# A change to a kernel

A Trainium2 kernel in raw Bass. Each change is traced through the code before it is run; then its result is given, and at the end why.

## The inputs

From the reference program:

~~~python
D_MODEL = 1024
BATCH = 1
SEQ = 256
DEPTH = 2
MLA_HEADS = 8
QK_NOPE = 64
QK_ROPE = 32
V_HEAD = 64
Q_LORA = 256
KV_LORA = 256
ROPE_THETA = 10000.0
ATTN_BLOCK = 128
SC_GROUPS = 8
SC_WIDTH = 512
SC_K = 3
CF_GROUPS = 8
CF_WIDTH = 512
CF_K = 31
GM_GROUPS = 4
GM_WIDTH = 512
GM_CHUNK = 128
N_BRANCH = 4
FFN_HIDDEN = -(-8 * D_MODEL // (3 * 256)) * 256
N_IN = Q_LORA + KV_LORA + QK_ROPE + 3 * SC_WIDTH + 2 * CF_WIDTH + 2 * GM_WIDTH + N_BRANCH * D_MODEL
EPS = 1e-6
CHUNK = 64
N_MEM = 256
NORM_EPS = 1e-6
NEG_INF = -1e30
RWKV_HEADS = 8
RWKV_HEAD_DIM = 64
RWKV_DIM = RWKV_HEADS * RWKV_HEAD_DIM
RWKV_DECAY_RANK = 64
RWKV_A_RANK = 64
RWKV_V_RANK = 32
RWKV_GATE_RANK = 128
RWKV_LNX_EPS = 1e-5 * RWKV_HEAD_DIM
RWKV_SIZES = (RWKV_DIM, RWKV_DIM, RWKV_DIM, RWKV_DECAY_RANK, RWKV_A_RANK, RWKV_GATE_RANK)
RWKV_COLS = sum(RWKV_SIZES)
DSA_HEADS = 8
DSA_HEAD_DIM = 64
DSA_DIM = DSA_HEADS * DSA_HEAD_DIM
IDX_HEADS = 8
IDX_DIM = 64
DSA_TOPK_MAX = 256
Q_BLOCK = 128
def setup_inputs(seed=0):
    out = dict(first_inputs(seed))
    for name, value in second_inputs(seed + 1).items():
        if name != "x":
            out[name + "_2"] = value
    return out
def setup_inputs(seed=0):
    import zlib
    import numpy as np
    out = dict(_drawn_inputs(seed))
    spreads = {}
    factors = {'mla_q_norm': 7.928,
     'mla_kv_norm': 5.704,
     'cf_conv_b': 2.674,
     'cf_ln_b': 4.345,
     'gm_ln_b': 3.812,
     'gm_bs': 5.0,
     'gate_b': 4.464,
     'norm_mix_2': 5.937,
     'rwkv_w2_2': 25.582,
     'rwkv_a0_2': 8.0,
     'rwkv_v0_2': 3.642,
     'rwkv_kk_2': 64.0,
     'rwkv_ka_2': 8.0,
     'rwkv_lnx_g_2': 64.0,
     'rwkv_lnx_b_2': 64.0,
     'dsa_q_norm_2': 55.007,
     'dsa_k_norm_2': 58.519,
     'idx_k_norm_2': 50.946,
     'norm_mem_2': 34.821,
     'mem_tok_norm_2': 31.7,
     'mem_q_norm_2': 33.262,
     'mem_k_norm_2': 33.202,
     'norm_ffn_2': 37.293,
     'moe_bias_2': 58.528,
     'rwkv_w0_2': 3.644}
    for name, (base, spread) in spreads.items():
        noise = np.random.default_rng([zlib.crc32(name.encode()), seed]).standard_normal(out[name].shape)
        drawn = base * np.exp(spread * noise) if base else spread * noise
        out[name] = jnp.asarray(drawn.astype(out[name].dtype))
    for name, factor in factors.items():
        out[name] = (out[name] * factor).astype(out[name].dtype)
    return out
~~~

## The kernel

This version passes the check below. Parts that the changes do not touch are left out, as marked.

~~~python
import numpy as np
from contextlib import ExitStack
import concourse.bass as bass
from concourse import mybir
S = 256
F32 = mybir.dt.float32
F32R = mybir.dt.float32r
I32 = mybir.dt.int32
U32 = mybir.dt.uint32
ALU = mybir.AluOpType
ACT = mybir.ActivationFunctionType
AXX = mybir.AxisListType.X
MUL, ADD, SUB, MAX, MIN = ALU.mult, ALU.add, ALU.subtract, ALU.max, ALU.min
# ... lines 14 to 24 left out
    off, at = {}, 0
    for l in range(2):
        for key, _, n in VECS1 + VECS2:
# ... lines 28 to 31 left out
class Step:
    def __init__(self, kind):
        self.kind = kind
class Space:
    def __init__(self, v, i, free):
        self.v, self.i, self.free, self.out = v, i, free, "held"
# ... lines 38 to 40 left out
    def take(self):
        n = len(self.views)
        i = next(j % n for j in range(self.i, self.i + n) if self.now[j % n] is None or self.now[j % n].out != "held")
        self.i = (i + 1) % n
        self.now[i] = Space(self.views[i], i, self.now[i].out if self.now[i] else None)
        return self.now[i]
# ... lines 47 to 49 left out
    def next(self, name, inc=1):
        if name not in self.sem:
            self.sem[name] = self.ctx.enter_context(self.nc.semaphore(name))
            self.count[name] = 0
        self.count[name] += inc
        return self.sem[name], self.count[name]
# ... lines 56 to 58 left out
    def wait_ge(self, *signals):
        for sem, value in flat(signals):
            if self.seen.get(sem.name, 0) < value:
                self.e.wait_ge(sem, value)
                self.seen[sem.name] = value
# ... lines 64 to 77 left out
    at, turns = list(at), 0
# ... lines 79 to 83 left out
        gens.sort(key=lambda a: a[2])
# ... lines 85 to 107 left out
    for _ in g:
# ... lines 109 to 126 left out
def build(nc, ctx, ins, out):
    P = Signals(nc, ctx)
# ... lines 129 to 131 left out
    SLOT, NRAW, NSPL, AHEAD, AHEAD_TILE = 1024, 4, 4, 2, 4
# ... lines 133 to 135 left out
    X = sb("X", 2048)
# ... lines 137 to 141 left out
    SC = sb("SC", 6 * 512)
# ... lines 143 to 153 left out
    Scr = Ring([SC[:, i * 512:(i + 1) * 512] for i in range(6)])
# ... lines 155 to 167 left out
    def pair(ap):
        return ap.rearrange("p (t s) -> p t s", s=S)
    def row(ap):
        return ap.rearrange("p t s -> p (t s)")
    x3 = pair(X[:, :])
    h2 = [pair(t[:, :]) for t in (HH, HL)]
    def vec(key, l, i=0, n=1):
        o = VO[key, l] + i
        return VEC[:, o:o + n]
# ... lines 177 to 192 left out
    def bc(ap, n):
        return ap.unsqueeze(1).broadcast_to([ap.shape[0], n, ap.shape[-1]])
    def kcols(split):
        return lambda k: (split[0][:, k, :], split[1][:, k, :])
    def step(kind):
        st = Step(kind)
        steps.append(st)
        return st
    def bank(ring):
        b = ring.take()
        b.ps = b.v
        b.full = None
        return b
    def a_bank(full=True):
        b = bank(Ab)
        b.at = b.i + 4
# ... lines 209 to 211 left out
    def emptied(b):
        b.out = P.next(f"ps{b.at}_out")
        return b.out
    units, marks = [], [0]
    class Slots:
# ... lines 217 to 224 left out
        def take(self):
            self.i = (self.i + 1) % len(self.slots)
            return self.i, self.slots[self.i]
    def used_by(hi, lo, free):
        a = Step("use")
        a.hi, a.lo, a.free = hi, lo, free
# ... lines 231 to 234 left out
    def unit_of(src, m, n, rows=None):
# ... lines 236 to 238 left out
        f, raw = raws.take()
        _, split = splits.take()
        u.raw_after, u.split_after, raw.last, split.last = raw.last, split.last, u, u
        u.raw = P.next(f"w_raw{f}" if rows is None else f"w_rows{f}", 16)
        u.hi = P.next("w_hi")
        u.lo = P.next("w_lo")
        u.free = None
# ... lines 246 to 257 left out
        p.mark = P.next("gemm")
        u.free = p.mark
        return p
    def gemm(kind, banks, kt, rhs, rdy, fields, ending=False, closing=False):
        wide = SLOT // (kt * 128) if kt <= 4 else 1
        for n, blocks in enumerate(banks):
            st = step("gemm")
            st.kind = kind
            st.bk = bank(Gb)
            st.bk.at = st.bk.i
            st.kt, st.rhs, st.rdy, st.n = kt, rhs, rdy, n
            st.pieces, held = [], None
            for t, (arr, b) in enumerate(blocks):
                for k0, k1 in chunks(kt):
                    b0 = b - b % wide
                    key = (id(arr), b0, k0)
                    if held is None or held[0] != key:
                        held = (key, unit(arr, b0, wide, k0, k1))
                    st.pieces.append(piece(held[1], (b - b0) * kt * 128, t, k0, k1))
            if closing:
                st.split_to = held[1].i + 1 + min(AHEAD, len(banks) - 1 - n)
            else:
                st.split_to = held[1].i + 1 + AHEAD + (ending and n == len(banks) - 1)
            st.bk.full = st.pieces[-1].mark
            fields(n, st)
            if st.bk.out == "held" and kind != "gelu":
                emptied(st.bk)
            yield
    def pairs(arr, b0, nb):
        return [[(arr, b) for b in range(i, min(i + 2, b0 + nb))] for i in range(b0, b0 + nb, 2)]
    def split(dst, src, rdy, fac=1.0):
        st = step("split")
        st.dst, st.src, st.rdy, st.fac = dst, src, rdy, fac
        st.hi, st.lo = P.next("sp_hi"), P.next("sp_lo")
        return [st.hi, st.lo]
    def sums(src, nt, fold=True):
        o = Step("sums")
        o.src, o.nt, o.bk, o.wait, o.end = src, nt, a_bank(full=False), [], None
        o.seen, o.total, o.fold = 0, None, fold
# ... lines 297 to 305 stand in the diff
            n = o.seen
            o.seen += 1
            if not o.fold:
                sums_part(o, sq, n == 0, n == o.nt // 2 - 1)
# ... lines 310 to 319 stand in the diff
    def sums_pair(o, t0, rdy, keep=1):
        st = step("square")
        st.sc, st.src, st.t0, st.rdy = Scr.take(), o.src[:, t0:t0 + 2, :], t0, rdy
        st.done = P.next("square")
        o.wait.append(st)
        sums_pe(o, keep)
    def mean_rs(src, nt, scale, eps, rdy, final=1.0, o=None):
# ... lines 327 to 334 left out
        st = mean(o, scale, eps, final)
        yield
        return spread(st)
    def mean(o, scale, eps, final=1.0):
        st = step("mean")
        st.o, st.scale, st.eps, st.final, st.sc = o, scale, eps, final, Scr.take()
        emptied(o.bk)
        st.rs = P.next("rs")
        return st
    def spread(mn):
        st = step("spread")
        st.bk, st.sc, st.rdy = a_bank(), mn.sc, mn.rs
        mn.sc.out = st.bk.full
        return st.bk
    def head_rs(kind, src, nt, scale, eps, rdy, fields, heads=2, floor=None):
        w = heads
        bk = a_bank(full=False)
        for t0 in range(0, nt, 2):
# ... lines 353 to 359 left out
        hr.bk, hr.sums, hr.sc, hr.n = bk, st.done, Scr.take(), nt * 2 * w
        hr.scale, hr.eps, hr.floor = scale, eps, floor
# ... lines 362 to 364 left out
        done = []
        for t0 in range(0, nt, 2):
# ... lines 367 to 370 left out
        hr.sc.out = st.bk.full
        return done
    def rmsnorm(src, nt, gkey, l, dst, rdy, war=None, o=None):
        bk = yield from mean_rs(src, nt, 1.0 / (128 * nt), 1e-6, rdy, o=o)
# ... lines 375 to 383 left out
    x_ready = [None] * 4
# ... lines 385 to 389 left out
    def next_head():
        stage_no[0] += 1
        if stage_no[0] < len(HEADS):
            off = HEADS[stage_no[0]][2]
            xg[0] = h2 if off is None else big2(off, 8, S)
            xg_rdy.clear()
    def x_parts(p):
        if stage_no[0] >= len(HEADS):
# ... lines 398 to 412 stand in the diff
        sums_pair(x_sums[0], 2 * p, x_ready[p], keep=4)
    class Wide:
        def __init__(self, kind, banks, rhs, rdy):
            self.kind, self.jobs = kind, []
            self.rdy, self.rhs = rdy, rhs
            for blocks in banks:
                b = bank(Gb)
                b.at = b.i
                us = [unit(arr, blk, 1, 0, 8) for arr, blk in blocks]
                self.jobs.append((b, us, [piece(u, 0, t, 0, 8) for t, u in enumerate(us)]))
                b.full = self.jobs[-1][2][-1].mark
        def part(self, k0, k1):
            for i, (b, us, pieces) in enumerate(self.jobs):
                st = step("wide")
                st.bk, st.pieces, st.k0, st.k1, st.rhs, st.rdy = b, pieces, k0, k1, self.rhs, self.rdy
# ... lines 428 to 434 stand in the diff
                st.bk = b
                then.append(fields(n, st))
                if raw is not None:
# ... lines 438 to 443 stand in the diff
        st.rsb = raw.rsb
# ... lines 445 to 451 stand in the diff
            tables = rope_tables(ins["positions"], VEC[:, NVEC - 2:NVEC - 1], (COS, SIN))
            next(tables)
            for p in range(4):
                xp = x_parts(p)
                x_squares(p)
                x_low(xp)
                if p == 1:
                    step("first_units").split_to = AHEAD
            rope[0] = finish(tables)
        raw.rhs, raw.rdy = kcols(xg[0]), dict(xg_rdy)
        w = Wide(kind, banks, raw.rhs, raw.rdy)
        for k0, k1 in zip(parts, parts[1:]):
            w.part(k0, k1)
            sums_pe(x_sums[0], 4 - k1 // 2)
        sums_pe(x_sums[0])
        mn = mean(x_sums[0], 1.0 / 1024, 1e-6)
        w.part(parts[-1], 8)
        bk = spread(mn)
        st = step("rsb")
# ... lines 471 to 479 stand in the diff
        yield
        w.part(6, 8)
        w.take_out(fields, None)
        yield
        yield from gemm(kind, banks[2:], 8, rhs, rdy, lambda n, st: fields(n + 2, st), True)
# ... lines 485 to 489 left out
    def normed_x(raw):
        toks, before = {}, None
        def parts(st):
            st.sc.out = split([d[:, st.t:st.t + 2, :] for d in h2], pair(st.sc.v), [st.done])
            toks[st.t] = toks[st.t + 1] = st.sc.out
        for t in range(0, 8, 2):
# ... lines 496 to 500 left out
            if before is not None:
                parts(before)
                yield
# ... lines 504 to 537 stand in the diff
        st.dst, st.src, st.rdy, st.queue = dst, src, rdy, queue
        st.done = P.next("ld_" + slot, 16)
        return st.done
    def take_up(dst, src, war=None):
# ... lines 542 to 544 left out
    def attention(nh, q, kk, scale, v, dst, dv, rdy, nks=(256, 256), pen=None):
        kept, turned, done = {}, {}, []
# ... lines 547 to 590 left out
    def rope_tables(pos, freq, tables):
        first = step("rope_load")
        first.sc, first.sc2 = Scr.take(), Scr.take()
        first.pos, first.freq, first.ld = pos.partition_broadcast(128), freq, P.next("ld_pos", 16)
        done = []
# ... lines 596 to 607 left out
    def block1_mix(l):
# ... lines 609 to 628 left out
        zero.CA, zero.ZS, zero.rdy = CA, ZS, list(x_ready)
# ... lines 630 to 641 left out
        raw = start("copy_rs", pairs(wa, 0, 4), to_c, POST)
# ... lines 643 to 682 left out
        def conv():
# ... lines 684 to 868 left out
        M2 = big2(13312, 8, S)
        mt = {}
        for b, (src, key, W) in enumerate(((BcS, "s", "w_o_sc"), (GUS, "g", "w_o_gm"), (CYS, "y", "w_o_cf"), (CP2, "o", "w_o_mla"))):
            gb = {"s": 1, "g": 3, "y": 2, "o": 0}[key]
            def to_m(n, st, b=b, gb=gb):
# ... lines 874 to 881 left out
                if b == 3:
                    mt[n] = split([x[:, 2 * n:2 * n + 2, :] for x in M2], M[:, 2 * n:2 * n + 2, :], st.done)
            yield from gemm("merge", pairs(ins[W][l], 0, 8), 4, kcols(src), late[key], to_m)
# ... lines 885 to 891 stand in the diff
        def to_f(j0):
            def f(n, st):
                st.sc, st.gp, st.th, st.done = Scr.take(), P.next("up_gate"), P.next("up_th"), P.next("up_rs")
                emptied(st.bk)
                rsb_read.append(st.done)
                def then():
                    step("up_rs").a = st
                    def in_parts():
                        fd[j0 + n] = split([x[:, j0 + n, :] for x in F2], st.sc.v[:, 0:S], [st.done])
                        st.sc.out = fd[j0 + n]
                    return in_parts
# ... lines 903 to 909 stand in the diff
                late.pop(0)()()
            yield
        late.pop(0)()()
        return fd
    def block1_ffn(l):
        F2 = big2(0, 22, S)
        fd = yield from first_up(ins["w_ffn_g"][l], ins["w_ffn_u"][l], 22, F2, POST)
# ... lines 917 to 923 stand in the diff
                rope[1] = finish(tables)
            yield
        residual_rms(Y, yd, 1.0, ys)
# ... lines 927 to 932 left out
    after = []
    def added(g, keep=1):
        for _ in g:
            while after:
                p = after.pop(0)
                xp = x_parts(p)
# ... lines 939 to 946 left out
    def block2_mix(l):
        w_in = ins["w_in_2"][l]
        SW = big(19744, 2176)
        rhs = kcols(h2)
        CS = big(0, 15, S)
        CP = big(12032, 15, 257)
        zero = step("zero2")
        zero.CP, zero.rdy = CP, list(x_ready)
        zero.done = P.next("zero")
# ... lines 956 to 963 left out
        def to_first(n, st):
            if n == 0:
                mixed(st, 12, 2, 64, [(CP[0:64, 12 + u, 1:257], st.bk.ps[64 * u:64 * u + 64, 0:S]) for u in range(2)])
            elif n == 1:
# ... lines 968 to 974 stand in the diff
              ld("act", "sw1", SW[0:64, 512:1024], ins["rwkv_a2_2"][l], old),
# ... lines 976 to 984 left out
        BT, KTl, BH, KH, Y = (big(12032 + 1024 * i, 4, S) for i in range(5))
# ... lines 986 to 996 left out
        def projections():
# ... lines 998 to 1019 left out
            side, parts = decays(), normed_x(raw)
# ... lines 1021 to 1031 left out
        def rwkv():
# ... lines 1033 to 1091 left out
            for blk in range(2):
# ... lines 1093 to 1098 left out
                at = (7936, 2048)[blk]
# ... lines 1100 to 1105 left out
            def banks(st, n):
                st.bks = [used_bank() for _ in range(n)]
                return [b.out for b in st.bks]
            def half(kind, g, n):
# ... lines 1110 to 1286 left out
        M2 = big2(2048, 8, S)
        mt, done = {}, {}
# ... lines 1289 to 1355 left out
        before = stage_end[0]
# ... lines 1357 to 1364 left out
        vals.bks, vals.full = [bank(Gb) for _ in range(2)], [None, None]
# ... lines 1366 to 1380 left out
        st = step("values3_out")
        st.bks, st.V, st.war = vals.bks, V, before
# ... lines 1383 to 1393 left out
        for _ in out:
# ... lines 1395 to 1409 left out
        F2 = big2(0, 22, S)
        fd = yield from first_up(ins["ffn_wg_2"][0], ins["ffn_wu_2"][0], 22, F2, ADDED)
# ... lines 1412 to 1438 left out
        st = step("identity")
        st.IDR, st.TRI, st.TRIR, st.ONESR = IDR, TRI, TRIR, ONESR
        st.rdy, st.done = [rdy, moe["ld"]], P.next("moe_ident")
# ... lines 1442 to 1445 left out
        st = step("logits")
        st.p, st.bk, st.RTs, st.rt, st.x = p, moe["lg"], RTs, moe["rt"], xg[0]
        st.rdy = [xg_rdy[2 * p], xg_rdy[2 * p + 1]]
# ... lines 1449 to 1457 left out
    def block2_moe():
        tiles = []
        sums_pe(x_sums[0])
        st = step("mean_moe")
        st.o, st.RSM, st.scale, st.eps = x_sums[0], RSM, 1.0 / 1024, 1e-6
        emptied(st.o.bk)
        st.rs = P.next("rs")
        rs = st.rs
        logits(3)
        st = step("route")
        st.bk, st.rs, st.RSM, st.BI, st.ld = moe["lg"], rs, RSM, BI, moe["ld"]
        st.LG, st.M8, st.IX, st.IXF, st.OH, st.MASK, st.EX, st.GT = LG, M8, IX, IXF, OH, MASK, EX, GT
        emptied(st.bk)
        st.d, st.ex, st.mask = P.next("rt_d"), P.next("rt_exp"), P.next("route")
        rt = st
        st = step("ranks")
        st.bk, st.MASK, st.TRIR, st.ONESR, st.RK, st.rdy = a_bank(), MASK, TRIR, ONESR, RK, [rt.mask, moe["idr"]]
        rk = emptied(st.bk)
        st = step("gates")
        st.r, st.rs, st.RSM, st.EX, st.OH, st.GT = rt, rs, RSM, EX, OH, GT
        xt_turns(1)
        st = step("ranking")
        st.RK, st.REV, st.KEY, st.K8, st.PICK, st.TMP, st.EJ, st.EK, st.ROWS, st.IDF, st.IDI, st.rdy = RK, REV, KEY, K8, PICK, TMP, EJ, EK, ROWS, IDF, IDI, rk
        st.MASK, st.RKM, st.RKS = MASK, RKM, RKS
        st.rows, st.done = P.next("moe_rows"), P.next("moe_ranks")
# ... lines 1483 to 1579 left out
        def down_expert(t):
            at = [expert_unit(t, 24 + i) for i in range(11)]
# ... lines 1582 to 1596 left out
        st = step("place_gates")
        st.TMP, st.PICK, st.RSM, st.GM, st.GT, st.done = TMP, PICK, RSM, GM, GT, P.next("moe_gates")
# ... lines 1599 to 1625 left out
    t_vec = P.next("ld_vec", 16)
# ... lines 1627 to 1637 left out
    def pe_program(e):
        E = Engine(e, own["pe"])
# ... lines 1640 to 1643 left out
        def mm(o, l, r, first=True, end=True):
# ... lines 1645 to 1647 left out
        def gemm_step(st):
# ... lines 1649 to 1652 left out
            for p in st.pieces:
                E.wait_ge(p.u.hi)
                E.wait_ge(p.u.lo)
                for k in range(p.k0, p.k1):
                    if byk:
                        E.wait_ge(st.rdy[k])
                    c = slice(p.col + (k - p.k0) * 128, p.col + (k - p.k0 + 1) * 128)
                    r = product(st.bk.ps[:, p.t * S:(p.t + 1) * S], (p.u.whi[:, c], p.u.wlo[:, c]), st.rhs(k), k == 0, k == st.kt - 1)
                r.then_inc(p.mark[0])
        def wide(st):
            E.wait_ge(st.bk.free)
            for p in st.pieces:
                E.wait_ge(p.u.hi)
                E.wait_ge(p.u.lo)
                for k in range(st.k0, st.k1):
                    E.wait_ge(st.rdy[k])
                    c = slice(k * 128, (k + 1) * 128)
                    r = product(st.bk.ps[:, p.t * S:(p.t + 1) * S], (p.u.whi[:, c], p.u.wlo[:, c]), st.rhs(k), k + p.t == 0, k == 7 and p is st.pieces[-1])
                if st.k1 == 8:
# ... lines 1672 to 1681 stand in the diff
        def spread(st):
            E.wait_ge(st.rdy)
# ... lines 1684 to 1687 left out
        def hsums(st):
            E.wait_ge(st.sq)
# ... lines 1690 to 1707 left out
        def kr_rope(st):
# ... lines 1709 to 1715 left out
        def values1(st):
            E.wait_ge(st.rdy)
            for g, (pa, pb) in enumerate(st.pieces):
# ... lines 1719 to 1721 left out
                for tb, p in enumerate((pa, pb)):
# ... lines 1723 to 1727 left out
                    r.then_inc(p.mark[0])
        def rows_of_weights(st):
            E.wait_ge(st.rdy)
            for k0, (pa, pb) in zip(st.k0s, st.pieces):
# ... lines 1732 to 1734 left out
                for tb, p in enumerate((pa, pb)):
# ... lines 1736 to 1740 left out
                    r.then_inc(p.mark[0])
# ... lines 1742 to 1823 left out
        def g_product(st):
# ... lines 1825 to 1830 left out
            for j in range(4):
                for x, b in enumerate(st.bks):
                    for c in range(2):
                        t0 = g.blk * 128 + 64 * c
# ... lines 1835 to 1837 left out
        def g_low(st):
            for g, bks in zip(st.halves, (st.bks[0:2], st.bks[2:4])):
                for b in bks:
                    E.wait_ge(b.free)
                for j in range(4):
                    for x, b in enumerate(bks):
                        for c in range(2):
                            t0 = g.blk * 128 + 64 * c
# ... lines 1846 to 1995 left out
        def tile_up(st):
# ... lines 1997 to 1999 left out
            for p in st.pieces:
# ... lines 2001 to 2006 left out
                r.then_inc(p.mark[0])
# ... lines 2008 to 2013 left out
        def tile_down(st):
            for b in st.bks:
                E.wait_ge(b.free)
            for p in st.pieces:
                E.wait_ge(p.u.hi)
                E.wait_ge(p.u.lo)
                for k, at in p.k0:
                    for m, b in enumerate(st.bks):
                        E.wait_ge(st.t.ft[k][m])
                        first, end = k == 0, k == (10, 9)[st.half]
                        r = product(b.ps[:, :], [x[:, k, :] for x in st.FT[m]], [x[:, at:at + 512] for x in (p.u.whi, p.u.wlo)], first, end)
                r.then_inc(p.mark[0])
# ... lines 2026 to 2042 left out
        for st in steps:
            if st.kind in table:
                table[st.kind](st)
    def act_program(e):
        E = Engine(e, own["act"])
        made = [0]
        def high_parts(upto):
            for u in units[made[0]:upto]:
                E.wait_ge(u.raw)
                if u.split_after is not None:
                    E.wait_ge(u.split_after.free)
                e.activation(u.whi, u.buf, ACT.Copy).then_inc(u.hi[0])
# ... lines 2055 to 2059 left out
        def split_step(st):
            E.wait_ge(st.rdy)
            e.activation(st.dst[0], st.src, ACT.Copy, scale=st.fac).then_inc(st.hi[0])
        def square(st):
            E.wait_ge(st.rdy)
# ... lines 2065 to 2072 stand in the diff
            e.activation(st.dst, st.src, ACT.Copy).then_inc(st.done[0])
        def rsb(st):
            E.wait_ge(st.war)
            E.wait_ge(st.bk.full)
            e.activation(RSB[:, :], st.bk.ps[:, 0:S], ACT.Copy).then_inc(st.bk.out[0])
        def y_out(st):
# ... lines 2079 to 2086 stand in the diff
            s = st.sc.v
            E.wait_ge(st.gp)
            e.activation(s[:, S:2 * S], s[:, 0:S], ACT.Tanh, scale=0.5).then_inc(st.th[0])
        def hsums(st):
            E.wait_ge(st.rdy)
            E.wait_ge(st.sc.free)
            e.activation(pair(st.sc.v[:, 0:st.m * S]), st.src, ACT.Square).then_inc(st.sq[0])
        def copy(st):
            E.wait_ge(st.war)
            E.wait_ge(st.bk.full)
            e.activation(st.dst, st.src, ACT.Copy).then_inc(st.bk.out[0])
        def glu(st):
            E.wait_ge(st.sc.free)
            E.wait_ge(st.bk.full)
            e.activation(st.sc.v, st.bk.ps[:, :], ACT.Tanh, scale=0.5).then_inc(st.bk.out[0])
        def q(st):
            E.wait_ge(st.bk.full)
            e.activation(st.QT[0:96, 2 * st.p:2 * st.p + 2, :], pair(st.bk.ps[0:96, :]), ACT.Copy).then_inc(st.bk.out[0])
        def values1(st):
            for tb, b in enumerate(st.bks):
                E.wait_ge(b.full)
                e.activation(st.V[:, tb, :], b.ps[:, :], ACT.Copy).then_inc(b.out[0])
        def values3_out(st):
            E.wait_ge(st.war)
            for tb, b in enumerate(st.bks):
                E.wait_ge(b.full)
                e.activation(st.V[:, tb, :], b.ps[:, :], ACT.Copy).then_inc(b.out[0])
        def scores(st):
            E.wait_ge(st.max)
            E.wait_ge(st.sc.free, st.su.free)
            for b in range(2):
                ins = e.activation(st.p3[:, b, :], pair(st.bk.ps[:, :])[:, b, :], ACT.Exp, bias=st.st.v[:, 2 + b:3 + b],
                                   scale=float(st.scale), accum_out=st.su.v[:, b:b + 1])
# ... lines 2120 to 2127 left out
        def att_turn(st):
            E.wait_ge(st.sc.free)
            E.wait_ge(st.bk.full)
            if st.nks[0] == 256:
                e.activation(st.sc.v, st.bk.ps[:, :], ACT.Copy).then_inc(st.bk.out[0])
            else:
                tp, p3 = pair(st.bk.ps[:, :]), pair(st.sc.v)
                e.activation(p3[:, 0, :], tp[:, 0, :], ACT.Copy)
                e.activation(p3[:, 1, 128:256], tp[:, 1, 128:256], ACT.Copy).then_inc(st.bk.out[0])
        def conv_z(st):
            E.wait_ge(st.sc.free)
            E.wait_ge(st.z)
            e.activation(pair(st.sc.v), st.CY[:, 2 * st.p:2 * st.p + 2, :], ACT.Tanh, scale=0.5).then_inc(st.th[0])
        def gelu(st):
# ... lines 2142 to 2144 left out
            e.activation(s, st.src, ACT.Square).then_inc(st.sq[0])
# ... lines 2146 to 2241 left out
        def g_out(st):
            for c, b in enumerate(st.bks):
                t0 = st.g.blk * 128 + 64 * c
# ... lines 2245 to 2305 left out
        for st in steps:
# ... lines 2307 to 2310 left out
    def dve_program(e):
        E = Engine(e, own["dve"])
# ... lines 2313 to 2321 left out
        def tt(o, a, b, op):
            return e.tensor_tensor(o, a, b, op)
# ... lines 2324 to 2329 left out
        def rsqrt(dst, src, scale, eps, w, done, final=1.0, floor=None, out=None):
# ... lines 2331 to 2357 left out
        def scaled_mean(src, scale, eps, w, done, root, final=1.0):
# ... lines 2359 to 2361 left out
            ts(v, src, float(scale * by), float(eps * by), MUL, ADD).then_inc(done[0])
# ... lines 2363 to 2370 left out
        def fold(st):
            E.wait_ge(st.before)
            E.wait_ge(st.sq.done)
            tt(st.sc.v, st.sc.v, st.sq.sc.v, ADD).then_inc(st.done[0])
        def mean(st):
            o = st.o
            E.wait_ge(st.sc.free)
            E.wait_ge(o.end)
            scaled_mean(o.bk.ps[:, 0:2], st.scale, st.eps, 2, o.bk.out, st.rs, final=st.final)
        def hrs(st):
            E.wait_ge(st.sc.free)
            E.wait_ge(st.sums)
            rsqrt(st.sc.v[:, 0:st.n], st.bk.ps[:, 0:st.n], st.scale, st.eps, st.n, st.rs, floor=st.floor, out=st.bk.out)
        def scaled(st):
            s3 = pair(st.sc.v)
            E.wait_ge(st.rdy, t_vec)
            E.wait_ge(st.bk.full)
            E.wait_ge(st.sc.free)
            for u in range(2):
                ins = stt(s3[:, u, :], st.src[:, st.t + u, :], st.gains[u], st.bk.ps[:, 0:S], MUL, MUL)
# ... lines 2391 to 2397 stand in the diff
            s3 = pair(st.sc.v)
            E.wait_ge(st.rdy, t_vec)
# ... lines 2400 to 2403 left out
        def copy_rs(st):
            E.wait_ge(st.rsb, st.war)
            E.wait_ge(st.bk.full)
            tt(st.dst, pair(st.bk.ps[:, :]), bc(RSB[:, :], 2), MUL).then_inc(st.bk.out[0])
        def shift_rs(st):
# ... lines 2409 to 2415 left out
        def up_gate(st):
# ... lines 2417 to 2419 left out
        def up_rs(st):
            st = st.a
            s, ps = st.sc.v, st.bk.ps
            E.wait_ge(st.gp, st.th)
            E.wait_ge(E.tick(stt(s[:, S:2 * S], s[:, S:2 * S], 1.0, s[:, 0:S], ADD, MUL)))
# ... lines 2425 to 2437 stand in the diff
            E.wait_ge(st.bk.full)
            a = E.tick(tt(kr[64:96, 0:S], kr[64:96, 0:S], COS[64:96, :], MUL))
            tt(kr[64:96, S:2 * S], ps[64:96, S:2 * S], SIN[64:96, :], MUL).then_inc(st.bk.out[0])
            E.wait_ge(a, st.bk.out)
            tt(st.KT[64:96, :, :], bc(kr[64:96, 0:S], 8), bc(kr[64:96, S:2 * S], 8), ADD).then_inc(st.done[0])
        def glu(st):
# ... lines 2444 to 2446 left out
            tt(st.dst, st.dst, pair(st.sc.v), MUL).then_inc(st.done[0])
        conv_at = {}
        def conv(st):
# ... lines 2450 to 2462 left out
        def conv_mean(st):
# ... lines 2464 to 2467 left out
            for i in range(2):
                c = st.CY[:, 2 * i:2 * i + 2, :]
                tt(c, c, bc(st.sc.v[:, 0:S], 2), SUB).then_inc(st.cen[i][0])
# ... lines 2471 to 2484 left out
        def conv_y(st):
            z = st.a.CY[:, 2 * st.a.p:2 * st.a.p + 2, :]
            E.wait_ge(st.a.z, st.a.th)
            stt(z, pair(st.a.sc.v), 1.0, z, ADD, MUL).then_inc(st.done[0])
        def q_turn(st):
# ... lines 2490 to 2494 left out
            tt(s3, pair(st.bk2.ps[64:96, :]), bc(SIN[64:96, :], 2), MUL).then_inc(st.bk2.out[0])
# ... lines 2496 to 2600 left out
        def rope_table(st):
            ang, kx, o = st.a.sc.v[:, 256:512], st.a.sc2.v[:, 0:S], st.o
            shift_, add = ((0.25, np.pi / 2), (0.0, 0.0))[st.j]
# ... lines 2604 to 2615 left out
        def shift(st):
            CP, CS, t0, m, pp = st.CP, st.CS, st.t0, st.m, st.pp
# ... lines 2618 to 2720 left out
        def heads(ps, n=8):
# ... lines 2722 to 2759 left out
        def g_out(st):
            g = st.g
            for c, b in enumerate(st.bks):
                t0 = g.blk * 128 + 64 * c
# ... lines 2764 to 2845 left out
        def route(st):
# ... lines 2847 to 2849 left out
            for b in range(2):
                ins = stt(LG[:, b, :], st.bk.ps[:, 8 * b:8 * b + 8], st.RSM[:, b:b + 1], st.BI, MUL, ADD)
                if b:
                    ins.then_inc(st.bk.out[0])
                    last = st.bk.out
                else:
                    first = E.tick(ins)
# ... lines 2857 to 2906 left out
        def place_gates(st):
# ... lines 2908 to 2913 left out
            ts(st.GM[:, :, :, 0], bc(st.RSM, 8), 0.5, None, MUL).then_inc(st.done[0])
        def choose(st):
            t = st.t
            E.wait_ge(st.rdy, st.war)
# ... lines 2918 to 2920 left out
        def gather(st):
            if st.z and not st.t.i:
                E.wait_ge(st.war)
# ... lines 2924 to 2930 left out
        def tile_value(st):
            E.wait_ge(st.t.sides, st.war)
# ... lines 2933 to 2943 left out
                    tt(st.DD[m][1], b.ps[:, :], st.DD[m][0].bitcast(F32), SUB).then_inc(b.out[0])
        table = dict(ranks=ranks, choose=choose, gather=gather, tile_gate=tile_gate, tile_value=tile_value, tile_turn=tile_turn,
# ... lines 2946 to 2952 stand in the diff
                     kk=kk, kk_norm=head_scaled, y_norm=head_scaled, gain_norm=gain_norm, rw_decay=rw_decay, rw_new_key=rw_new_key,
                     rw_receptance=rw_receptance, rw_keys=rw_keys, rw_keys_end=rw_keys_end, rw_bonus=rw_bonus, g_product=g_product, g_low=g_low,
                     g_diag=g_diag, g_double=g_double, g_merge=g_merge, g_state=g_state, g_out=g_out, state=state, y_state=y_state, y_center=y_center,
                     y_gate=y_gate, rope2=rope2, index=index, index_mask=index_mask, top8=top8, penalty=penalty, route=route)
        for st in steps:
# ... lines 2958 to 2961 left out
    def pool_program(e):
        E = Engine(e, own["pool"])
        E.wait_ge(E.tick(e.memset(RS[:, 144:192], -0.5)))
        def mean(st):
            E.wait_ge(st.o.bk.out)
            e.tensor_tensor(st.sc.v[:, 2:4], RS[:, 0:2], RS[:, 144:146], ALU.pow).then_inc(st.rs[0])
        def gm_root(st):
            E.wait_ge(st.mean)
# ... lines 2970 to 2982 left out
        for st in steps:
            if st.kind in table:
                table[st.kind](st)
        for u in units:
            if u.rows is not None:
# ... lines 2988 to 2990 left out
                e.indirect_dma_start(u.buf, None, u.src, bass.IndirectOffsetOnAxis(ap=u.rows[0], axis=0)).then_inc(u.raw[0], 16)
    def sp_program(e):
        E = Engine(e, own["sp"])
        e.dma_start(VEC[:, :], ins["vecs"]).then_inc(t_vec[0], 16)
        for i in range(4):
            e.dma_start(X[:, i * 512:(i + 1) * 512], ins["xT"][:, i * 512:(i + 1) * 512]).then_inc(t_x[i][0], 16)
        for u in units:
# ... lines 2998 to 3004 left out
            e.dma_start(u.buf.rearrange("p (m n) -> p m n", n=u.n), u.src).then_inc(u.raw[0], 16)
        for i in range(4):
            E.wait_ge(x_ready[i])
# ... lines 3008 to 3012 left out
    with nc.Block() as block:
        @block.tensor
        def _(e):
            pe_program(e)
        @block.scalar
        def _(e):
            act_program(e)
        @block.vector
        def _(e):
            dve_program(e)
        @block.gpsimd
        def _(e):
            pool_program(e)
        @block.sync
        def _(e):
# ... lines 3028 to 3063 left out
        for key, name, n in VECS1 + VECS2:
# ... lines 3065 to 3140 left out
    ins = {k: nc.dram_tensor("in_" + k, a.shape, mybir.dt.from_np(a.dtype), kind="ExternalInput").ap() for k, a in arrays.items()}
# ... lines 3142 to 3146 left out
~~~

## The check

Each version is built for the chip and then run in the instruction-level simulator with its race detector on. The run must end, and the outputs must be finite and agree with the reference within bounds. A version can fail by a data race, a semaphore race, a deadlock, NaN or inf, wrong values, a read of memory that it has not written, or a refusal by the build. The simulator fills memory that was never written with NaN and refuses most reads of bytes that still belong to an earlier tile. The race detector takes semaphore waits and drains, with what follows from them, as order. Queue order serves between TensorE's matmuls and transposes, except in the row-tile case below; on another engine it does not order a compute instruction's write after an earlier compute instruction's read, whatever the distance. It also counts as data races, when nothing orders them, two engines on one PSUM bank and 32-partition quadrant, reads included; two matmuls from different row tiles of one tiling mode into one bank and quadrant; and two Pool instructions in which different Q7 cores both read or both write the same 16 partitions, the cores being counted from each operand's start partition. A wait on an engine's compute instruction covers its earlier compute instructions. Most reads of SBUF or PSUM bytes last written under another tensor's name are refused, padding included.

## Change 1, to the kernel above

~~~diff
--- before.py
+++ after.py
@@ -297,9 +297,18 @@
         return o
     def sums_part(o, sq, first, last):
         st = step("sums")
-        st.o, st.sq, st.first, st.last = o, sq, first, last
+        st.o, st.sq, st.first, st.last, st.us, st.rdy = o, sq, first, last, (0, 1), sq.done
         o.end = st.done = P.next("sums")
         sq.sc.out = st.done
+    def sums_half(o, sq, u):
+        st = step("sums")
+        st.o, st.sq, st.first, st.last, st.us, st.rdy = o, sq, False, u == 1, (u,), sq.done
+        o.end = st.done = sq.sc.out = P.next("sums")
+    def fold_in(o, sq):
+        st = step("fold")
+        st.sc, st.sq, st.before = o.total.sc, sq, o.total.done
+        st.done = sq.sc.out = P.next("fold")
+        o.total = st
     def sums_pe(o, keep=0):
         while len(o.wait) > keep:
             sq = o.wait.pop(0)
@@ -310,10 +319,7 @@
             elif n == 0:
                 o.total = sq
             elif n < 3:
-                st = step("fold")
-                st.sc, st.sq, st.before = o.total.sc, sq, o.total.done
-                st.done = sq.sc.out = P.next("fold")
-                o.total = st
+                fold_in(o, sq)
             else:
                 sums_part(o, o.total, True, False)
                 sums_part(o, sq, False, True)
@@ -398,15 +404,17 @@
             return None
         key, l, _ = HEADS[stage_no[0]]
         st = step("x_parts")
-        st.p, st.gains, st.rdy = p, [vec(key, l, 2 * p + u) for u in range(2)], x_ready[p]
+        st.p, st.gains = p, [vec(key, l, 2 * p + u) for u in range(2)]
+        st.rdy = x_ready[p] if isinstance(x_ready[p], list) else [x_ready[p]] * 2
         st.dst = [d[:, 2 * p:2 * p + 2, :] for d in xg[0]]
         st.hi, st.lo = [P.next("xp_hi") for _ in range(2)], [P.next("xp_lo") for _ in range(2)]
         for u in range(2):
             xg_rdy[2 * p + u] = [st.hi[u], st.lo[u]]
         return st
-    def x_low(xp):
+    def x_low(xp, us=(0, 1)):
         if xp is not None:
-            step("x_low").xp = xp
+            st = step("x_low")
+            st.xp, st.us = xp, us
     def x_squares(p):
         if p == 0:
             x_sums[0] = sums(x3, 8)
@@ -428,7 +436,7 @@
                 st.split_to = us[-1].i + 1
                 if k1 == 8:
                     st.split_to = self.jobs[-1][1][-1].i + 1 + min(i + 1, AHEAD)
-        def take_out(self, fields, raw):
+        def take_out(self, fields, raw, ahead=None):
             then = []
             for n, (b, us, pieces) in enumerate(self.jobs):
                 st = step(self.kind + "_w")
@@ -438,6 +446,8 @@
                     raw_fields(st, raw)
                 elif st.bk.out == "held":
                     emptied(st.bk)
+                if n == ahead:
+                    step("first_units").split_to = self.jobs[-1][1][-1].i + 1 + 2 * AHEAD
             while then:
                 then = [g for g in [f() for f in then if f is not None] if g is not None]
     def raw_fields(st, raw):
@@ -445,7 +455,7 @@
         if st.bk.out == "held":
             emptied(st.bk)
         rsb_read.append(st.bk.out)
-    def start(kind, banks, fields, parts):
+    def start(kind, banks, fields, parts, ahead=None):
         raw = Step("raw")
         raw.key, raw.l, _ = HEADS[stage_no[0]]
         if stage_no[0] == 0:
@@ -471,9 +481,11 @@
         st.bk, st.war = bk, list(rsb_read)
         rsb_read.clear()
         raw.rsb = emptied(st.bk)
-        w.take_out(fields, raw)
+        w.take_out(fields, raw, ahead)
         next_head()
         return raw
+    def last_apart(banks):
+        return banks[:-1] + [[b] for b in banks[-1]]
     def gemm_late(kind, banks, rhs, rdy, fields):
         w = Wide(kind, banks[:2], rhs, rdy)
         w.part(0, 6)
@@ -504,34 +516,71 @@
             before = st
         parts(before)
         return toks
-    POST, ADDED = (0, 4, 6), (0, 6)
+    POST, ADDED = (0, 1, 2, 4, 6), (0, 6)
     def residual_rms(m, rdy, fac, o):
-        sums_pe(o)
         mn = mean(o, fac * fac / 1024, 1e-6, fac)
         bk = spread(mn)
-        xp = []
-        for p in range(4):
+        step("first_units").split_to = len(units) + 4
+        sc = [Scr.take() for _ in range(4)]
+        mul = []
+        def scale(t0, n, last=False):
+            st = step("res_scale")
+            h = slice(t0 % 2 * S, (t0 % 2 + n) * S)
+            st.m, st.bk, st.rdy, st.sc, st.v = m[:, t0:t0 + n, :], bk, rdy, sc[t0 // 2], pair(sc[t0 // 2].v[:, h])
+            st.x, st.n = x3[:, t0:t0 + n, :], n
+            st.scaled = emptied(bk) if last else P.next("res_scaled")
+            mul.append(st)
+        def add():
             st = step("residual")
-            st.p, st.m, st.bk, st.rdy, st.sc = p, m[:, 2 * p:2 * p + 2, :], bk, rdy, Scr.take()
-            st.scaled = emptied(bk) if p == 3 else P.next("res_scaled")
-            st.done = st.sc.out = x_ready[p] = P.next("x_sum")
-            if p == 3:
-                x_squares(p)
-            xp.append(x_parts(p))
-            if p < 3:
-                x_squares(p)
-            if p:
-                x_low(xp[p - 1])
-        x_low(xp[3])
+            st.a = mul.pop(0)
+            st.done = st.a.sc.out = P.next("x_sum")
+            return st.done
+        scale(0, 1)
+        first = add()
+        scale(1, 1)
+        x_ready[0] = [first, add()]
+        xp = [x_parts(0)]
+        x_squares(0)
+        x_low(xp[0], (0,))
+        scale(2, 2)
+        x_low(xp[0], (1,))
+        x_ready[1] = add()
+        xp.append(x_parts(1))
+        x_squares(1)
+        scale(4, 2)
+        x_low(xp[1])
+        x_ready[2] = add()
+        xp.append(x_parts(2))
+        x_squares(2)
+        scale(6, 2, True)
+        x_low(xp[2])
+        x_ready[3] = add()
+        x_squares(3)
+        x_low(x_parts(3))
     def y_out(Y, key, l, war, ys, yd):
+        last = []
         def f(n, st):
             sq = st.sq = Step("square")
-            sq.sc, sq.t0, sq.done = Scr.take(), 2 * n, P.next("square")
-            ys.wait.append(sq)
-            st.dst, st.gains, st.war = Y[:, 2 * n:2 * n + 2, :], [vec(key, l, 2 * n + u) for u in range(2)], war
+            st.t, st.w, st.at = 2 * n, 2, 0
+            if n > 2:
+                st.t, st.w, st.at = 3 + n, 1, (n - 3) * S
+                last.append(last[0] if last else Scr.take())
+                sq.sc = last[0]
+            else:
+                sq.sc = Scr.take()
+            sq.t0, sq.done = st.t, P.next("square")
+            st.dst, st.gains, st.war = Y[:, st.t:st.t + st.w, :], [vec(key, l, st.t + u) for u in range(st.w)], war
             yd.append(emptied(st.bk))
-            if n:
-                sums_pe(ys, 1)
+            if n < 3:
+                ys.wait.append(sq)
+                sums_pe(ys, 0 if n < 2 else 1)
+            elif n == 3:
+                fold_in(ys, ys.wait.pop(0))
+                sums_part(ys, ys.total, True, False)
+                last.append(sq)
+            else:
+                sums_half(ys, last[1], 0)
+                sums_half(ys, sq, 1)
         return f
     def ld(queue, slot, dst, src, rdy=None):
         st = step("load")
@@ -885,7 +934,7 @@
         Y = big(0, 8, S)
         yd, ys = [], sums(Y, 8)
         gread = list(mt.values())
-        yield from gemm_late("y_out", pairs(ins["w_out"][l], 0, 8), kcols(M2), {k: mt[k // 2] for k in range(8)}, y_out(Y, "npo", l, gread, ys, yd))
+        yield from gemm_late("y_out", last_apart(pairs(ins["w_out"][l], 0, 8)), kcols(M2), {k: mt[k // 2] for k in range(8)}, y_out(Y, "npo", l, gread, ys, yd))
         residual_rms(Y, yd, 0.5, ys)
     def first_up(Wg, Wu, nt, F2, parts):
         fd, late = {}, []
@@ -903,7 +952,7 @@
                 late.append(then)
                 return then
             return f
-        raw = start("up_gate", [[(Wg, j), (Wu, j)] for j in range(2)], to_f(0), parts)
+        raw = start("up_gate", [[(Wg, j), (Wu, j)] for j in range(2)], to_f(0), parts, 1)
         late.clear()
         for _ in rest_raw("up_gate", [[(Wg, j), (Wu, j)] for j in range(2, nt)], raw, to_f(2)):
             if len(late) > 1:
@@ -917,7 +966,7 @@
         Y = big(11264, 8, S)
         yd, ys = [], sums(Y, 8)
         tables = rope_tables(ins["positions_2"], VEC[:, NVEC - 1:NVEC], (COS2, SIN2))
-        for n, _ in enumerate(gemm("y_out", pairs(ins["w_ffn_out"][l], 0, 8), 22, kcols(F2), fd, y_out(Y, "nfo", l, None, ys, yd), True)):
+        for n, _ in enumerate(gemm("y_out", last_apart(pairs(ins["w_ffn_out"][l], 0, 8)), 22, kcols(F2), fd, y_out(Y, "nfo", l, None, ys, yd), True)):
             if l and n == 1:
                 next(tables)
             if l and n == 2:
@@ -968,7 +1017,7 @@
                 mixed(st, 14, 1, 128, [(CP[:, 14, 1:257], st.bk.ps[:, 0:S])])
             else:
                 to_p(4, st)
-        raw = start("shift_rs", [[(w_in, 12)], [(w_in, 13)], [(w_in, 4), (w_in, 5)]], to_first, ADDED if l else POST)
+        raw = start("shift_rs", [[(w_in, 12)], [(w_in, 13)], [(w_in, 4), (w_in, 5)]], to_first, ADDED if l else POST, 0)
         hd = {}
         old = stage_end[0]
         lw = [ld("act", "sw0", SW[0:64, 0:512], ins["rwkv_w2_2"][l], old),
@@ -1672,10 +1721,10 @@
                     r.then_inc(p.mark[0])
         def sums_step(st):
             o, sq = st.o, st.sq
-            E.wait_ge(sq.done)
+            E.wait_ge(st.rdy)
             E.wait_ge(o.bk.free, t_cst)
             v = pair(sq.sc.v)
-            for u in range(2):
+            for u in st.us:
                 for b in range(2):
                     r = mm(o.bk.ps[:, b:b + 1], v[:, u, b * 128:(b + 1) * 128], ONES[:, 0:1], st.first and u + b == 0, st.last and u + b == 2)
             r.then_inc(st.done[0])
@@ -2065,8 +2114,9 @@
             E.wait_ge(st.sc.free)
             e.activation(pair(st.sc.v), st.src, ACT.Square).then_inc(st.done[0])
         def x_parts(st):
-            E.wait_ge(st.rdy, t_vec)
+            E.wait_ge(t_vec)
             for u in range(2):
+                E.wait_ge(st.rdy[u])
                 e.activation(st.dst[0][:, u, :], x3[:, 2 * st.p + u, :], ACT.Copy, scale=st.gains[u]).then_inc(st.hi[u][0])
         def v_first(st):
             E.wait_ge(st.rdy)
@@ -2079,8 +2129,9 @@
             E.wait_ge(st.war, t_vec)
             E.wait_ge(st.sq.sc.free)
             E.wait_ge(st.bk.full)
-            e.activation(st.sq.sc.v, st.bk.ps[:, :], ACT.Square).then_inc(st.sq.done[0])
-            for u in range(2):
+            w = st.w * S
+            e.activation(st.sq.sc.v[:, st.at:st.at + w], st.bk.ps[:, 0:w], ACT.Square).then_inc(st.sq.done[0])
+            for u in range(st.w):
                 ins = e.activation(st.dst[:, u, :], st.bk.ps[:, u * S:(u + 1) * S], ACT.Copy, scale=st.gains[u])
             ins.then_inc(st.bk.out[0])
         def up_gate(st):
@@ -2391,7 +2442,7 @@
             ins.then_inc(st.done[0])
         def x_low(st):
             xp = st.xp
-            for u in range(2):
+            for u in st.us:
                 E.wait_ge(xp.hi[u])
                 stt(xp.dst[1][:, u, :], x3[:, 2 * xp.p + u, :], xp.gains[u], xp.dst[0][:, u, :].bitcast(F32), MUL, SUB).then_inc(xp.lo[u][0])
         def scaled_rsb(st):
@@ -2425,13 +2476,14 @@
             stt(s[:, 0:S], ps[:, S:2 * S], 0.5, s[:, S:2 * S], MUL, MUL).then_inc(st.bk.out[0])
             E.wait_ge(st.bk.out)
             tt(s[:, 0:S], s[:, 0:S], RSB[:, :], MUL).then_inc(st.done[0])
+        def res_scale(st):
+            E.wait_ge(st.rdy, st.sc.free)
+            E.wait_ge(st.bk.full)
+            tt(st.v, st.m, bc(st.bk.ps[:, 0:S], st.n), MUL).then_inc(st.scaled[0])
         def residual(st):
-            E.wait_ge(st.rdy, st.sc.free)
-            E.wait_ge(st.bk.full)
-            tt(pair(st.sc.v), st.m, bc(st.bk.ps[:, 0:S], 2), MUL).then_inc(st.scaled[0])
-            E.wait_ge(st.scaled)
-            x = x3[:, 2 * st.p:2 * st.p + 2, :]
-            tt(x, x, pair(st.sc.v), ADD).then_inc(st.done[0])
+            a = st.a
+            E.wait_ge(a.scaled)
+            tt(a.x, a.x, a.v, ADD).then_inc(st.done[0])
         def kr_rope(st):
             kr, ps = st.sc.v, st.bk.ps
             E.wait_ge(st.rope)
@@ -2946,7 +2998,7 @@
                      tile_down=tile_down, scatter=add_x_step, identity=identity, mean_moe=mean_moe, ranking=ranking, gates=gates, place_gates=place_gates,
                      split=split_step, x_low=x_low, scaled_rsb=scaled_rsb, copy_rs=copy_rs, copy_rs_w=copy_rs, shift_rs=shift_rs, shift_rs_w=shift_rs,
                      up_gate=up_gate, up_gate_w=up_gate, up_rs=up_rs,
-                     fold=fold, mean=mean, hrs=hrs, scaled=scaled, residual=residual, kr_rope=kr_rope, glu=glu, conv=conv,
+                     fold=fold, mean=mean, hrs=hrs, scaled=scaled, res_scale=res_scale, residual=residual, kr_rope=kr_rope, glu=glu, conv=conv,
                      conv_mean=conv_mean, conv_z=conv_z, conv_y=conv_y, q_turn=q_turn, scores=scores, scores_pen=scores_pen, att_out=att_out, times=times,
                      short=short, gelu=gelu, gm_gelu=gelu, gelu_end=gelu_end, gm_stats=gm_stats, gm_root=gm_root, gm_norm=gm_norm, gm_mix=gm_mix, half_bias=half_bias, merge=merge, add_x=add_x_step, add_x_w=add_x_step,
                      rope_table=rope_table, shift=shift, rw_low=rw_low, decay=decay, cumsum=cumsum, v_low=v_low, v_mix=v_mix,
~~~

### Trace

1. The hunks in order.
- `sums_part` gains `us` and `rdy`. New `sums_half` (one 256-column half) and `fold_in` (the old fold body).
- `sums_pe` calls `fold_in`.
- `x_parts` takes `rdy` as two entries; `x_low` takes `us`.
- `take_out` and `start` gain `ahead`, which adds a `first_units` step. New `last_apart`.
- `POST` becomes (0,1,2,4,6).
- `residual_rms` splits into `res_scale` and `residual`, takes four `Scr` slots at once and splits four units ahead.
- `y_out` handles five banks, the last two with one block each and sharing one `Scr` slot.
- Callers: `block1_mix`, `first_up`, `block1_ffn`, `block2_mix`.
- Engine code: `sums_step`, `x_parts`, `y_out`, `x_low`, `res_scale`, `residual`, the DVE table.

2. `last_apart` on four pairs gives (0,1),(2,3),(4,5),(6),(7). In `y_out`, n=0..2 gives t=0,2,4 with w=2. n=3 gives t=3+3=6, w=1, at=0; n=4 gives t=7, w=1, at=256. `gemm_late` passes n+2 for banks[2:], so 2,3,4 follow 0,1. All eight Y blocks are written once, and w=256 reads only `ps[:, 0:256]`, which the single piece with t=0 wrote.

3. Is the list `last` indexed rightly? n=3 appends the slot, then `sq`: [slot, sq3]. n=4 appends `last[0]`, giving [slot, sq3, slot]; `sq.sc` is the slot, and `last[1]` is still sq3. The slot stays "held" until `sums_half`, so no other take gets it between. ACT writes columns 0:256 and later 256:512 after the same `sc.free`. PE reads half 0 after sq3.done and half 1 after sq4.done.

4. Are the sums complete? n=0: `sums_pe(ys, 0)` makes sq0 the total. n=1: seen=1, folded in. n=2: keep 1, so sq2 waits. n=3: `fold_in(ys, ys.wait.pop(0))` pops sq2, then `sums_part(total, True, False)`. n=4: the two halves, the second with last=True. The wait list ends empty, so dropping `sums_pe(o)` from `residual_rms` loses nothing. `first` holds only at the total's u+b=0; column 1 then finds its bit clear and overwrites, and later matmuls add. The stop falls at u=1, b=1 (sum 2) of the last half. `o.end` is the last half's signal, which the DVE `mean` waits for.

5. PE order at n=3 and n=4: gemm 3, sums of the total, gemm 4, sums halves. The total waits for the DVE fold of sq2, which waits for ACT's square at n=2. That square precedes every later ACT wait. No cycle arises there.

6. Splitting at the last bank with kt=22 (three units a block): step n=3 covers up to `held[1].i + 1 + 2`, so the final unit is split in step n=4, before last+1 to last+3. Unit `last` needs unit last-4 freed, in gemm 3. Unit last+3 needs last-1 freed, a piece of gemm 4 that needs only units already split. Forward only.

7. `first_units` in `residual_rms`: split slots number four, so units N..N+3 wait for the marks of N-4..N-1, all from PE pieces of y_out already placed earlier. The next stage opens with exactly four units in each visible start (2x2 or 1+1+2). Could a later, smaller `split_to` split a unit twice? The passing `Wide.part` already goes back: job 1 sets a larger value and job 0 of the next part a smaller one. The line setting `made[0]` is left out, but that behaviour is already exercised.

8. `take_out` with ahead: upto last+1+4, so unit last+4 needs the slot of `last`, freed by the part ending at k1=8. That part is placed before `take_out` and needs only xg, bank and already split units. For `shift_rs`, ahead=0 places it after the first bank's step; the same marks apply. Its raw loads need the splits of earlier units, already made.

9. `POST`: parts (0,1),(1,2),(2,4),(4,6), then (6,8). The keeps are 4-0=4, 3, 2, 1, then 0. In `wide`, start is `k + p.t == 0`, so in part (0,1) only t=0, k=0 clears the bits; t=1 then overwrites its own columns, and later parts accumulate. k=0..7 are each visited once.

10. Scratch slots in `residual_rms`: the ring has six. `mean` takes one and `spread` releases it. Four are taken and held; each `add` releases one before the matching `x_squares` takes one, so four remain held at most, the old peak (four squares). `sc[0].out` is set by the first add and again by the second before any further take, so a later taker waits for the second. Whether other slots are held at entry is not printed, but the old four squares met the same limit.

11. `res_scale` shapes: n=1, t0=0 gives columns 0:256; t0=1 gives 256:512; n=2 gives 0:512. `pair` yields [128,1,256] or [128,2,256], matching `m` and `bc(..., st.n)`. One operand is PSUM and one is SBUF, which the Trainium skill's PSUM page permits for VectorE (at most one tensor input from PSUM). `emptied(bk)` belongs to the last `res_scale`; its increment covers the earlier DVE reads of the bank.

12. Same-engine data on DVE: `residual` waits `a.scaled` before reading `a.v`. `x_low` reads x after `xp.hi[u]`, which ACT raises only after `E.wait_ge(st.rdy[u])`, the matching x_sum. ACT reads x block 0 while DVE writes block 1: different bytes. `square` for pair 0 receives both signals through `x_ready[0]`.

13. Order of counts: x_sum is allocated in the order of the residual steps. xp_lo goes pair 0 u=0, u=1, then pairs 1, 2, 3, the order of the `x_low` steps. res_scaled follows the scale calls. DVE waits for hi[0] before `scale(2, 2)`, while ACT's `x_parts` at that point needs only the two first adds for its halves; the second is already behind in DVE order. No cycle.

14. Nested `x_ready[0]`: `wait_ge` flattens its arguments, and nested lists such as `split` results are already passed. `isinstance(..., list)` wraps tuple signals for the others. What the `added` path stores stands in left-out lines.

15. Did the earlier x_parts write bytes of Y still to be read? The old code also wrote pair 0 while m blocks 2..7 were unread. The new exposure is block 1 alone beside block 0's write. For `h2` the buffers are separate; the other offset is in the left-out `HEADS`.

16. Weighing: no fault was found. The riskiest access is the shared square slot at n=3 and n=4, closed by the held slot and the two `done` waits in `sums_step`. Next is the deeper split ahead, closed by marks that all lie earlier on PE. The forecast is a pass, with the remaining doubt in left-out lines.

Verdict before the run: it passes the check (chance of passing: 86 in 100).

### Result

The version passed the check. It also gave the right result on a Trainium2 chip.

## Why change 1 passed

A near version failed with a data race:

~~~text
PsumBankConflict: PSUM bank conflict (core 0): Activation READ(ps1) and the earlier PE WRITE(ps1) both use PSUM bank 1, partitions 0-31, and nothing orders them: the earlier instruction is PE instruction #2313 and engine Activation is only synchronized with PE instructions through #2297.
Prior Instruction I-3003 :  PE Matmult out=[dt.float32@ps1_set+256:[[512, 128], [1, 256]]] in=[dt.float32r@b83_13312_131_set+768:[[2048, 128], [1, 256]], dt.float32r@wl2_set+384:[[1024, 128], [1, 128]]] start_tensor_calc=False stop_tensor_calc=False tile_size=(128, 128) tile_position=(0, 0) 
[cut]
~~~

From that version to this one (the hunks that bear on the fault; 3 others are left out):

~~~diff
--- before.py
+++ after.py
@@ -280,5 +280,4 @@
                 st.split_to = held[1].i + 1 + AHEAD + (ending and n == len(banks) - 1)
             st.bk.full = st.pieces[-1].mark
-            st.mid, st.first_half = None, [p for p in st.pieces if p.t == 0][-1]
             fields(n, st)
             if st.bk.out == "held" and kind != "gelu":
@@ -490,4 +485,6 @@
         next_head()
         return raw
+    def last_apart(banks):
+        return banks[:-1] + [[b] for b in banks[-1]]
     def gemm_late(kind, banks, rhs, rdy, fields):
         w = Wide(kind, banks[:2], rhs, rdy)
@@ -562,18 +559,27 @@
         x_low(x_parts(3))
     def y_out(Y, key, l, war, ys, yd):
+        last = []
         def f(n, st):
             sq = st.sq = Step("square")
-            sq.sc, sq.t0, sq.half = Scr.take(), 2 * n, None
-            st.dst, st.gains, st.war = Y[:, 2 * n:2 * n + 2, :], [vec(key, l, 2 * n + u) for u in range(2)], war
-            if n == 3:
-                sq.half = [P.next("square") for _ in range(2)]
-                yd.append(emptied(st.bk))
-                sums_inside(st, ys)
-                sums_halves(ys, sq)
-                return
-            sq.done = P.next("square")
+            st.t, st.w, st.at = 2 * n, 2, 0
+            if n > 2:
+                st.t, st.w, st.at = 3 + n, 1, (n - 3) * S
+                last.append(last[0] if last else Scr.take())
+                sq.sc = last[0]
+            else:
+                sq.sc = Scr.take()
+            sq.t0, sq.done = st.t, P.next("square")
+            st.dst, st.gains, st.war = Y[:, st.t:st.t + st.w, :], [vec(key, l, st.t + u) for u in range(st.w)], war
             yd.append(emptied(st.bk))
-            ys.wait.append(sq)
-            sums_pe(ys)
+            if n < 3:
+                ys.wait.append(sq)
+                sums_pe(ys, 0 if n < 2 else 1)
+            elif n == 3:
+                fold_in(ys, ys.wait.pop(0))
+                sums_part(ys, ys.total, True, False)
+                last.append(sq)
+            else:
+                sums_half(ys, last[1], 0)
+                sums_half(ys, sq, 1)
         return f
     def ld(queue, slot, dst, src, rdy=None):
@@ -929,5 +935,5 @@
         yd, ys = [], sums(Y, 8)
         gread = list(mt.values())
-        yield from gemm_late("y_out", pairs(ins["w_out"][l], 0, 8), kcols(M2), {k: mt[k // 2] for k in range(8)}, y_out(Y, "npo", l, gread, ys, yd))
+        yield from gemm_late("y_out", last_apart(pairs(ins["w_out"][l], 0, 8)), kcols(M2), {k: mt[k // 2] for k in range(8)}, y_out(Y, "npo", l, gread, ys, yd))
         residual_rms(Y, yd, 0.5, ys)
     def first_up(Wg, Wu, nt, F2, parts):
@@ -961,5 +967,5 @@
         yd, ys = [], sums(Y, 8)
         tables = rope_tables(ins["positions_2"], VEC[:, NVEC - 1:NVEC], (COS2, SIN2))
-        for n, _ in enumerate(gemm("y_out", pairs(ins["w_ffn_out"][l], 0, 8), 22, kcols(F2), fd, y_out(Y, "nfo", l, None, ys, yd), True)):
+        for n, _ in enumerate(gemm("y_out", last_apart(pairs(ins["w_ffn_out"][l], 0, 8)), 22, kcols(F2), fd, y_out(Y, "nfo", l, None, ys, yd), True)):
             if l and n == 1:
                 next(tables)
@@ -2125,15 +2129,8 @@
             E.wait_ge(st.war, t_vec)
             E.wait_ge(st.sq.sc.free)
-            if st.sq.half is not None:
-                for u, there in enumerate((st.first_half.mark, st.bk.full)):
-                    E.wait_ge(there)
-                    h = slice(u * S, (u + 1) * S)
-                    e.activation(st.sq.sc.v[:, h], st.bk.ps[:, h], ACT.Square).then_inc(st.sq.half[u][0])
-                    ins = e.activation(st.dst[:, u, :], st.bk.ps[:, h], ACT.Copy, scale=st.gains[u])
-                ins.then_inc(st.bk.out[0])
-                return
-            E.wait_ge(st.bk.full)
-            e.activation(st.sq.sc.v, st.bk.ps[:, :], ACT.Square).then_inc(st.sq.done[0])
-            for u in range(2):
+            E.wait_ge(st.bk.full)
+            w = st.w * S
+            e.activation(st.sq.sc.v[:, st.at:st.at + w], st.bk.ps[:, 0:w], ACT.Square).then_inc(st.sq.done[0])
+            for u in range(st.w):
                 ins = e.activation(st.dst[:, u, :], st.bk.ps[:, u * S:(u + 1) * S], ACT.Copy, scale=st.gains[u])
             ins.then_inc(st.bk.out[0])
~~~

The place where it could most easily have broken is reading out the last part of `y_out` before the whole 512-column bank is finished. Here `last_apart` turns the last pair into `[6]` and `[7]`, each a block in a bank of its own from `bank(Gb)`. ACT's `y_out` waits for `E.wait_ge(st.bk.full)`, the mark of that bank's last piece, so PE has finished with the bank when ACT reads its 256 columns, while block 7 goes to another bank.

The near version kept both blocks in one bank. ACT waited only for `st.first_half.mark` and read columns 0:256 while PE went on to columns 256:512. The message fits: the PE write is to `ps1_set+256`, its operand `b83_13312_131_set+768` matches `M2 = big2(13312, 8, S)`, and ACT is ordered only through PE #2297, not #2313. The ACT instruction is not named; the square or the copy of half 0 is likely.

The deciding rule stands in both message and skill page: two engines may not touch one PSUM bank and 32-partition quadrant unordered. The skill page adds that disjoint columns of the bank collide too. Splitting by columns does not help; splitting by bank does. The passing version also ran right on a chip; no chip run of the near version is shown.

The trace in hindsight. The forecast was right. Steps 2 to 4 decided it: block coverage, the shared square slot and the sums. No step set out the real risk, ACT reading a bank that PE still writes; step 2 saw one block per late bank but did not draw the bank conclusion.

Step 2 is false in "the single piece with t=0 wrote": with `kt` 22 a block is 22 × 128 = 2816 columns against `SLOT` 1024, so at least three pieces, as step 6 itself says. Its conclusion stands, since `st.bk.full` is the last piece's mark.

Steps 7, 10, 14 and 15 rested on left-out lines: `made[0]`, slots held at entry, `added`, `HEADS`. The pass settles that these doubts caused no failure in the checked run.

To carry over. When a change lets ACT or VectorE read part of a matmul result early, check that PE has finished with the whole PSUM bank and quadrant, not just with those columns; giving each early part its own bank, with the wait on that bank's last matmul, keeps it in order.
